# A change to a kernel

A Trainium2 kernel in raw Bass. Each change is traced through the code before it is run; then its result is given, and at the end why.

## The inputs

From the reference program:

~~~python
D_MODEL = 1024
BATCH = 1
SEQ = 512
DEPTH = 2
N_HEADS_A = 8
HEAD_DIM_A = 64
WIDTH_A = N_HEADS_A * HEAD_DIM_A
DILATED_PATTERNS = ((128, 1), (512, 4), (2048, 16))
N_POOL_GROUPS = 4
POOL_WINDOWS = (2, 4, 8, 16)
WIDTH_B = D_MODEL // 2
POOL_GROUP_DIM = WIDTH_B // N_POOL_GROUPS
MIX_WIDTH_EVEN = WIDTH_A + WIDTH_B
IN_WIDTH_EVEN = 3 * WIDTH_A + WIDTH_B
REL_BUCKETS = 32
REL_MAX_DISTANCE = 2048
N_HEADS_C = 4
INNER_C = 2 * D_MODEL
HEAD_DIM_C = INNER_C // N_HEADS_C
CONV_WIDTH = 4
QKV_BLOCK = 4
MLSTM_CHUNK = 64
D_FF = 256 * ((8 * D_MODEL // 3 + 255) // 256)
FFN_RESIDUAL = 0.5
RMS_EPS = 1e-6
N_EVEN = (DEPTH + 1) // 2
N_ODD = DEPTH // 2
kernel_name = 'hybrid_dilated_pool_mlstm_macaron'
~~~

The reference program's inputs, by name, type and shape:

~~~text
x: float32 [1, 512, 1024]
rel_bias: float32 [32, 8]
norm_gains: float32 [2, 3, 1024]
ffn_w_gate: float32 [2, 2, 1024, 2816]
ffn_w_up: float32 [2, 2, 1024, 2816]
ffn_w_down: float32 [2, 2, 2816, 1024]
ev_w_in: float32 [1, 1024, 2048]
ev_q_gain: float32 [1, 64]
ev_k_gain: float32 [1, 64]
ev_pool_w: float32 [1, 4, 128, 128]
ev_pool_scale: float32 [1, 512]
ev_w_out: float32 [1, 1024, 1024]
od_w_in: float32 [1, 1024, 4096]
od_conv_w: float32 [1, 4, 2048]
od_conv_b: float32 [1, 2048]
od_wq: float32 [1, 512, 4, 4]
od_wk: float32 [1, 512, 4, 4]
od_wv: float32 [1, 512, 4, 4]
od_w_gates: float32 [1, 6144, 8]
od_b_gates: float32 [1, 8]
od_skip: float32 [1, 2048]
od_out_gain: float32 [1, 2048]
od_w_out: float32 [1, 2048, 1024]
~~~

## The kernel

This version passes the check below. Parts that the changes do not touch are left out, as marked.

~~~python
import math
from contextlib import ExitStack
import numpy as np
import concourse.bass as bass
from concourse import mybir
F32 = mybir.dt.float32
F32R = mybir.dt.float32r
ACT = mybir.ActivationFunctionType
ALU = mybir.AluOpType
LOG_EXP = "natural_log_exp_and_others"
P = 128
T = 512
DM = 1024
KX = DM // P
# ... lines 15 to 19 left out
EPS = 1e-6
HA, EA = 8, 64
NG = 4
WINDOWS = (2, 4, 8, 16)
PAD = 16
# ... lines 25 to 28 left out
HC = 4
INNER = 2 * DM
CT = INNER // P
HT_ = CT // HC
EC = INNER // HC
TAPS = 4
TT = T // P
Q_FFN = (0, 19, 32, 57)
Q_EIN, Q_EOUT = 13, 17
Q_OIN, Q_OOUT = 45, 53
# ... lines 39 to 45 left out
TH_ = T // 2
# ... lines 47 to 49 left out
SPREAD = (4, 0, 5, 1, 6, 2, 7, 3)
C_NORM, C_CONV, C_CONVB, C_SKIP, C_GAIN, C_PSC, C_QG, C_KG, C_BG = 0, 48, 112, 128, 144, 160, 164, 165, 166
NPAR = 167
K_ID, K_ONE, K_HS, K_MASK, K_FIX, K_SEL, K_ROW = 0, 128, 256, 384, 416, 480, 516
NCST = 521
# ... lines 55 to 59 left out
def shape_constants():
# ... lines 61 to 89 left out
    pick = np.zeros((P, 8 * P), np.float32)
    for n, m in enumerate(SPREAD):
        for half in range(2):
# ... lines 93 to 104 stand in the diff
        items += [(h, name, c) for name, c in head_order(h) if name != "sum"]
    return {item: r for r, item in enumerate(items)}
def trunk(nc, xT, par_d, cst_d, hot_d, relb_d, w3_d, wgr_d, poolw_d, pick_d, gu_d, down_d, down2_d, ein_d, eout_d,
          oin_d, oout_d, skew_d, out_d):
    ctx = ExitStack()
    with ctx:
        def sb(name, shape, dt=F32):
            return ctx.enter_context(nc.sbuf_tensor(name, shape, dt))
        def sem(name):
            return ctx.enter_context(nc.semaphore(name))
        x0 = -(-nc.sbuf_base // 32) * 32
        X = sb("X", [P, KX, T])
        RSTD = sb("RSTD", [P, T])
        SQ = sb("SQ", [P, T])
        PAR = sb("PAR", [P, NPAR])
        CST = sb("CST", [P, NCST])
        W3 = sb("W3", [P, 5, CT, 4])
        WP = sb("WP", [P, 2 * CT, 2 * HC])
# ... lines 123 to 131 left out
        TB = T * 4
        ring0 = region("ring", 2 * SLOTS * KMAX * P * 4)
        xr0 = region("x_region", 16 * TB)
        hr0 = region("h_region", 16 * TB)
        e0 = region("mixer_region", 35 * TB)
        tmp0 = region("tmp_region", 8 * TB)
        def at(name, shape, base, offset, dt=F32):
            return nc.alloc_sbuf_tensor_at(name, shape, dt, offset=base + offset)
# ... lines 140 to 142 left out
        LO = [at(f"LO{s}", [P, KMAX * P], ring0, 2 * s * SB, F32R) for s in range(SLOTS)]
        HI = [at(f"HI{s}", [P, KMAX * P], ring0, (2 * s + 1) * SB, F32R) for s in range(SLOTS)]
        TMP = at("TMP", [P, 8, T], tmp0, 0)
        XHL = at("XHL", [P, 2, KX, T], xr0, 0, F32R)
        XH, XL = XHL[:, 0], XHL[:, 1]
        HH = at("HH", [P, 8, T], hr0, 0, F32R)
# ... lines 149 to 153 left out
        RB = at("RB", [P, P], hr0, 2 * TB, F32R)
        QK = at("QK", [P, 8, T], e0, 0)
        SQB = at("SQB", [P, 8, T], e0, 8 * TB)
# ... lines 157 to 159 left out
        WSUM = at("WSUM", [P, 2, PAD + T], e0, 24 * TB + NG * (PAD + T) * 4)
        POOLW = at("POOLW", [P, NG, P], e0, 31 * TB)
        ROWH = at("ROWH", [P, T], tmp0, 5 * TB, F32R)
        ROWL = at("ROWL", [P, T], tmp0, 6 * TB, F32R)
        PICK = at("PICK", [P, 8 * P], e0, 32 * TB)
        PICKR = at("PICKR", [P, 8 * P], e0, 32 * TB, F32R)
        WGR = at("WGR", [P, 3, CT, 4, 2 * HC], e0, 29 * TB)
# ... lines 167 to 173 stand in the diff
        YH = at("YH", [P, CT, T], e0, 0, F32R)
        YL = at("YL", [P, CT, T], e0, CT * TB, F32R)
        SZ = at("SZ", [P, CT, T], hr0, 0)
# ... lines 177 to 184 stand in the diff
        VH = at("VH", [P, CT, T], e0, 0, F32R)
# ... lines 186 to 195 stand in the diff
        BFHL = FORMS[:, :, 0, :].rearrange("p m (k i t) -> p m k i t", k=4, i=4)
        BF, BFL = BFHL[:, 0], BFHL[:, 1]
        ASL, ASH = (FORMS[:, m, 1, :].rearrange("p (b i c) -> p b i c", b=2, i=4) for m in range(2))
        BFR = at("BFR", [P, 4, 4, TH_], e0, 16 * TB)
        ASR = at("ASR", [P, 2, 4, T], e0, 8 * TB)
        MID = at("MID", [P, 6, TH_], e0, 32 * TB)
        MIDS = MID[:, 0:4, :].rearrange("p (m n) t -> p m n t", m=2)
        DRAW = at("DRAW", [P, KMAX * P], tmp0, 4 * TB)
        DLO = at("DLO", [P, KMAX * P], tmp0, 4 * TB, F32R)
# ... lines 205 to 210 left out
        ones = CST[:, K_ONE:K_ONE + P]
# ... lines 212 to 214 left out
        PS = [BANKS[:, b, :] for b in range(8)]
        AUX = PS[4]
        moved = [sem(f"moved{m}") for m in range(KX)]
# ... lines 218 to 232 left out
        mem_clear = sem("mem_clear")
# ... lines 234 to 241 left out
        tap0, conv_step, xc_ready, sz_ready, prep_ready = (
            sem(n) for n in ("tap0", "conv_step", "xc_ready", "sz_ready", "prep_ready"))
        gate_sum, gate_rows, fg_rows, fg_abs, log_rows = (
            sem(n) for n in ("gate_sum", "gate_rows", "fg_rows", "fg_abs", "log_rows"))
# ... lines 246 to 259 stand in the diff
            sem(n) for n in ("one_done", "five_done", "six_done", "seven_done"))
        one_copied, five_copied, six_copied, seven_copied, three_done = (
            sem(n) for n in ("one_copied", "five_copied", "six_copied", "seven_copied", "three_done"))
# ... lines 263 to 271 left out
        ITEM = core_items()
        PARTS = TT - 1
# ... lines 274 to 286 left out
        SPREAD_BANK = (4, 5, 6, 7, 5, 4, 6, 7)
        def mix_bank(m):
            return 5 - m % 2
        def read_out(eng, item):
# ... lines 291 to 296 stand in the diff
        def read_through(eng, item):
            for r in range(ITEM[item] - 2, ITEM[item] + 1):
# ... lines 299 to 332 left out
        block = ctx.enter_context(nc.Block())
        @block.sync
        def _(sp):
# ... lines 336 to 351 left out
            def block_ffn(f, q0, after):
# ... lines 353 to 367 left out
                for n in range(SLOTS, NU):
                    u = n if n < plain else n ^ 1
                    if n % 2 == 0 and n // 2 >= PLAIN[f] + 2:
# ... lines 371 to 376 stand in the diff
                    elif n % 2 and p == ALONE[f]:
                        load_early(p + 1)
# ... lines 379 to 387 left out
                if f == 0:
                    sp.wait_ge(early_done, EARLY)
                    for side in range(2):
# ... lines 391 to 396 stand in the diff
                    sp.dma_start(WGR[:].rearrange("p a c o n -> p (a c o n)"), wgr_d).then_inc(prep_in, 16)
                    keys = w3_d[:, 1].rearrange("(g m) c i -> g m (c i)", m=4)
                    for n in range(4):
                        sp.dma_start(WKR[:, n].rearrange("p c i -> p (c i)"),
                                     keys[:, n, :].unsqueeze(1).to_broadcast([P // 4, 4, 4 * CT])
# ... lines 402 to 405 left out
                        first_pairs(2)
            def projection(q0, n, src, after):
# ... lines 408 to 416 stand in the diff
                        sp.wait_ge(num_done, 5 * HC)
                    load(q0 + n, j, after[j])
            def core_rows(q):
                sp.wait_ge(rows_out, 16)
                for h in range(HC):
                    if h:
                        sp.wait_ge(wt_exp, TT * h)
                    sp.dma_start(TMP[:, 6, :], head_rows(h, 0)).then_inc(max_in, 16)
                    if h == HC - 1:
                        sp.wait_ge(item_done, ITEM[(h - 1, "s", TT - 1)] + 1)
                        for c in range(HT_):
                            sp.dma_start(X[:, 2 * c:2 * c + 2, :],
                                         out_d[:, 2 * c:2 * c + 2, :]).then_inc(moved[c], 16)
                    if h:
                        sp.wait_ge(den_ready, h)
                    sp.dma_start(TMP[:, 7, :], head_rows(h, 1)).then_inc(floor_in, 16)
                sp.wait_ge(item_done, ITEM[(HC - 1, "s", TT - 1)] + 1)
            def x_tile(m):
                sp.dma_start(X[:, m, :], xT[:, m, :]).then_inc(moved[m], 16)
# ... lines 436 to 489 left out
        def _(pe):
            def unit(q, j, kt, hi, lo, order=None, ready=None, bank=None):
                bank = j if bank is None else bank
# ... lines 493 to 495 left out
            def products(j, bank, order, n0, n1, hi, lo, ready=None):
                for n in range(n0, n1):
# ... lines 498 to 503 left out
                    last = pe.matmul(PS[bank][:], LO[j][:, c], hi(k), start=False, stop=(n == len(order) - 1))
# ... lines 505 to 554 left out
            def block_ffn(f, q0, r):
                base = 4 * q0
                def product(out, w_hi, w_lo, tokens, fresh=True, shares=False):
                    for k in range(4):
# ... lines 559 to 563 left out
                        last = pe.matmul(out, w_lo[:, c], both[:, 0, :], start=False, stop=(k == 3),
# ... lines 565 to 665 left out
            def even_mixer():
# ... lines 667 to 723 left out
                def turn_values(m):
# ... lines 725 to 729 left out
                    for j in range(TT):
                        last = pe.transpose(PS[4][:, j * P:j * P + P], SQB[:, 4 + m, j * P:j * P + P], ident)
# ... lines 732 to 740 left out
                def half_product(n, m, bank, k0, k1, first):
                    slot, col = n % SLOTS, m % 2 * 4 * P
                    for k in range(k0, k1):
# ... lines 744 to 746 left out
                        last = pe.matmul(PS[bank][:], LO[slot][:, c], HH[:, first + k, :], start=False, stop=(k == 3))
# ... lines 748 to 778 left out
                def turn(st):
                    _, i = STEPS[st]
                    for half in range(2):
# ... lines 782 to 785 left out
                        for j in range(i + 1):
                            last = pe.transpose(PS[2 + half][:, j * P:j * P + P],
                                                TMP[:, 2 * (st % 2) + half, j * P:j * P + P], ident)
                        last.then_inc(pt_done, 1)
                def values(st):
# ... lines 791 to 800 left out
                    for j in range(i + 1):
                        for half in range(2):
                            head = 2 * hp + half
                            last = pe.matmul(PS[6 + hp % 2][EA * half:EA * half + EA, i * P:i * P + P],
# ... lines 805 to 832 left out
            def odd_mixer():
# ... lines 834 to 836 left out
                def bank(item):
                    r = ITEM[item]
                    if r >= 3:
                        pe.wait_ge(item_read[r % 3], r // 3)
                    return PS[5 + r % 3]
                for u in range(4, 2 * CT):
                    unit(q0 + u // 4, u % 4, KX, xh, xl)
                    m, z = u - GATE_UNIT, u - CT
                    if 0 <= m < CT and m % 4 == 3:
                        if m == 3:
                            pe.wait_ge(prep_ready, 2)
                        pe.wait_ge(xc_ready, m + 1)
                        for n in (m - 2, m):
                            for g, (tokens, tile) in enumerate(((XC, n - 1), (XC, n), (XM, n - 1), (XM, n))):
                                last = pe.matmul(AUX[32 * g:32 * g + 2 * HC, :], WP[:, g // 2 * CT + tile, :],
                                                 tokens[:, tile, :], start=(n == 1), stop=(n == CT - 1))
                        last.then_inc(gate_sum, 1)
                    if z == 9:
                        pe.wait_ge(gate_rows, 4)
                        pe.matmul(PS[5][0:32 + HC, :], CST[:, K_SEL:K_SEL + 32 + HC], TMP[:, 2, :], start=True,
                                  stop=True).then_inc(fg_rows, 1)
                    if z == 12:
                        pe.wait_ge(a_rows, 1)
                        for j in range(TT):
                            last = pe.transpose(PS[6][:, HC * j:HC * j + HC], TMP[0:HC, 4, j * P:j * P + P],
# ... lines 862 to 880 stand in the diff
                        last = pe.matmul(ps[:, j * P:j * P + P], XM[:, HT_ * h + c, j * P:j * P + P],
                                         (BD if h % 2 else BD0)[:, c, :], start=True, stop=True)
                    last.then_inc(item_done, 1)
                def score(h, j):
                    if j == 0:
                        read_through(pe, (h, "q", HT_ - 1))
                    ps, tile = bank((h, "s", j)), slice(j * P, j * P + P)
                    for c in range(HT_):
                        if j == TT - 1:
                            last = pe.matmul(ps[:, 0:P], XC[:, HT_ * h + c, tile], QT[:, c, :],
                                             start=(c == 0), stop=(c == HT_ - 1))
                            continue
                        keys, qh, ql = KEYS[h % 2][:, c, :, tile], QH[:, c, j * P:], QL[:, c, j * P:]
                        pe.matmul(ps[:, 0:T - P * j], keys[:, 0], qh, start=(c == 0), stop=False)
                        pe.matmul(ps[:, 0:T - P * j], keys[:, 0], ql, start=False, stop=False)
# ... lines 896 to 902 stand in the diff
                        elif name == "v":
                            value(h, c)
                        elif name == "sum":
# ... lines 906 to 908 left out
                    if h == 0:
                        pe.wait_ge(bank_free, 4 * Q_OOUT + 4)
                    one = SELR[:, HC:HC + 1].to_broadcast([P, P])
                    for j in range(PARTS):
                        pe.wait_ge(ptl_ready, PARTS * h + j + 1)
                        pth, ptl = PTH[:, PO[j]:PO[j + 1]], PTL[:, PO[j]:PO[j + 1]]
                        keys = slice(j * P, j * P + P)
                        for c in range(HT_):
                            if h and j == 0:
                                pe.wait_ge(num_read, HT_ * (h - 1) + c + 1)
# ... lines 919 to 953 left out
        def _(act):
            steps = [0]
            def link(ins):
                steps[0] += 1
                ins.then_inc(scalar_step, 1)
                act.wait_ge(scalar_step, steps[0])
            def split_hi(q, j, kt):
                act.wait_ge(weights_in[j], 16 * (q + 1))
                act.activation(HI[j][:, 0:kt * P], RAW[j][:, 0:kt * P], ACT.Copy).then_inc(hi_ready, 1)
# ... lines 963 to 989 left out
            def form_inputs(f, a):
# ... lines 991 to 994 left out
                act.activation(MID[:, 2:4, :], X[:, 4 + a, :].rearrange("p (h t) -> p h t", h=2), ACT.Copy,
                               scale=par(gain + 4 + a)).then_inc(form_in, 1)
# ... lines 997 to 1165 left out
            def even_mixer():
# ... lines 1167 to 1219 left out
                for st in range(NS + 1):
# ... lines 1221 to 1233 left out
                    if st in POOL_AT:
                        g = POOL_AT[st]
                        act.wait_ge(pool_mm, g + 1)
                        act.activation(HH[:, 4 + g, :], PS[7][:], ACT.Copy, scale=par(C_PSC + g)).then_inc(pool_hi, 1)
# ... lines 1238 to 1248 left out
            def odd_mixer():
                def silu_conv(c):
                    act.wait_ge(conv_step, 3 * c + 3)
# ... lines 1252 to 1258 stand in the diff
                                       bias=PAR[rows, C_BG:C_BG + 1]).then_inc(gate_rows, 1)
                def log_sigmoid():
                    act.preload_act_table_set(LOG_EXP)
                    act.wait_ge(fg_rows, 1)
                    act.activation(TMP[0:HC, 3, :], PS[5][32:32 + HC, :], ACT.Abs).then_inc(fg_abs, 1)
                    act.wait_ge(fg_abs, 1)
                    link(act.activation(TMP[0:HC, 3, :], TMP[0:HC, 3, :], ACT.Exp, scale=-1.0))
                    act.activation(TMP[0:HC, 3, :], TMP[0:HC, 3, :], ACT.Ln, bias=ones[0:HC, 0:1]).then_inc(log_rows, 1)
                def keys_high_part(i):
                    n = (i + HT_) % CT
                    if i < CT:
                        act.wait_ge(xc_ready, n + 1)
                        act.wait_ge(moved[n % HT_], X_OUT + 16 * (i // HT_))
                        act.activation(KEYS[0][:, n % HT_, 0, :], XC[:, n, :], ACT.Copy).then_inc(high_made, 1)
                def keys_out(i):
                    if 1 <= i <= CT - HT_:
                        act.wait_ge(low_made, START + i)
                        act.dma_start(keys_d[i - 1].bitcast(F32), KEYS[0][:, (i - 1) % HT_].bitcast(F32)).then_inc(moved[(i - 1) % HT_], 16)
                def query_high_part(h, c):
                    r = ITEM[(h, "q", c)]
                    act.wait_ge(item_done, r + 1)
                    act.activation(QH[:, c, :], PS[5 + r % 3][:], ACT.Copy).then_inc(high_made, 1)
                    act.activation(QT[:, c, :], PS[5 + r % 3][:, T - P:], ACT.Copy).then_inc(high_made, 1)
                for lq in range(8):
                    for j in range(SLOTS):
# ... lines 1284 to 1303 left out
                        if c == CT + 10:
# ... lines 1305 to 1307 left out
                            act.dma_start(skew_d[0:HC, 0:2, 0:T], TMP[0:HC, 2:4, :]).then_inc(rows_out, 16)
                def y_high(h, c):
                    if h >= 0:
                        act.wait_ge(y_ready, HT_ * h + c + 1)
                        act.activation(YH[:, HT_ * h + c, :], XC[:, HT_ * h + c, :], ACT.Copy).then_inc(yh_ready, 1)
                def root(h):
                    if h >= 0:
                        act.wait_ge(factor_ready, h + 1)
                        link(act.activation(RSTD[:], RSTD[:], ACT.Ln))
                        act.activation(RSTD[:], RSTD[:], ACT.Exp, scale=-0.5).then_inc(tstd_ready, 1)
# ... lines 1318 to 1330 stand in the diff
                    act.activation(VH[:, HT_ * h + c, 0:T - P], PS[5 + r % 3][:, 0:T - P], ACT.Copy).then_inc(vh_ready, 1)
                    act.activation(VLAST[:, c, :], PS[5 + r % 3][:, T - P:], ACT.Copy).then_inc(vh_ready, 1)
# ... lines 1333 to 1335 left out
                def weight(h, j):
                    if h and j:
                        act.wait_ge(key_sum, (TT - 1) * (h - 1) + j)
                        if j == TT - 1:
                            act.wait_ge(num_done, 5 * h - 1)
                    elif h:
                        act.wait_ge(sum_low, h)
                    act.activation(WT[j], TMP[:, 6, j * P:], ACT.Exp, scale=-1.0,
                                   bias=ACOL[:, j, h:h + 1]).then_inc(wt_exp, 1)
                def product_high(h, j):
# ... lines 1346 to 1389 stand in the diff
                for lq in range(4):
                    for j in range(SLOTS):
                        residual_tile(Q_OOUT + lq, j, 5 if lq >= 2 else None, 4 * (lq % 2) + j)
                        split_hi(Q_OOUT + lq + 1, j, 8)
# ... lines 1394 to 1405 left out
            def start_tile(m):
                act.wait_ge(moved[m], 16)
# ... lines 1408 to 1434 left out
        def _(dve):
            steps = [0]
            def link(ins):
                steps[0] += 1
                ins.then_inc(vector_step, 1)
                dve.wait_ge(vector_step, steps[0])
            def split_lo(q, j, kt):
                dve.wait_ge(hi_ready, 4 * q + j + 1)
                dve.tensor_tensor(LO[j][:, 0:kt * P], RAW[j][:, 0:kt * P], HI[j][:, 0:kt * P].bitcast(F32),
                                  ALU.subtract).then_inc(lo_ready, 1)
# ... lines 1445 to 1494 left out
            def block_ffn(f, q0, r, after):
# ... lines 1496 to 1517 left out
                def gate(p):
                    if p < PLAIN[f]:
                        src = PS[plain_bank(f, 2 * p)]
                        dve.wait_ge(unit_done, base + 2 * p + 1)
                    else:
                        src = PS[block_banks(p)[1]]
                        dve.wait_ge(gate_added, block_count(f, p) + 1)
                    dve.tensor_tensor(GT[:, p % 2, :], src[:], RSTD[:], ALU.mult).then_inc(bank_free, 1)
                def up(p):
                    dve.wait_ge(sr_ready, 22 * f + p + 1)
                    if p < PLAIN[f]:
                        src = PS[plain_bank(f, 2 * p + 1)]
                        dve.wait_ge(unit_done, base + 2 * p + 2)
                    else:
                        src = PS[block_banks(p)[0]]
# ... lines 1533 to 1707 left out
            def even_mixer():
# ... lines 1709 to 1719 left out
                low = RB[P // 2:, :].rearrange("p (h r) -> p h r", h=HA)
# ... lines 1721 to 1803 left out
            def odd_mixer():
# ... lines 1805 to 1812 left out
                def keys_low_part(i):
                    n = (i + HT_) % CT
                    dve.wait_ge(high_made, START + i + 1)
                    keys = KEYS[0][:, n % HT_]
# ... lines 1817 to 1848 left out
                def item(h, name, c):
                    r = ITEM[(h, name, c)]
                    dve.wait_ge(item_done, r + 1)
                    return PS[5 + r % 3], item_read[r % 3]
                def squares(h, n):
# ... lines 1854 to 1865 stand in the diff
                    dve.scalar_tensor_tensor(RSTD[:], PS[4][:], 1.0 / EC, RSTD[:], ALU.mult,
                                             ALU.add).then_inc(factor_ready, 1)
                def scale_numerator(h, c):
                    if c == 0:
                        dve.wait_ge(tstd_ready, h + 1)
                    if h:
                        dve.wait_ge(y_pre, HT_ * (h - 1) + c + 1)
                    dve.scalar_tensor_tensor(TMP[:, 2 + c, :], PS[c][:], par(C_GAIN + HT_ * h + c), RSTD[:],
                                             ALU.mult, ALU.mult).then_inc(num_read, 1)
                def add_skip(h, c):
                    ch = HT_ * h + c
                    dve.wait_ge(num_read, ch + 1)
                    dve.scalar_tensor_tensor(XC[:, ch, :], XC[:, ch, :], par(C_SKIP + ch), TMP[:, 2 + c, :],
                                             ALU.mult, ALU.add).then_inc(y_pre, 1)
                def value_low(h, c):
                    ps, read = item(h, "v", c)
                    dve.wait_ge(vh_ready, 2 * (HT_ * h + c) + 2)
                    dve.tensor_tensor(VL[:, c, 0:T - P], ps[:, 0:T - P], VH[:, HT_ * h + c, 0:T - P].bitcast(F32),
                                      ALU.subtract).then_inc(read, 1)
                def query_low(h, c):
                    ps, read = item(h, "q", c)
                    dve.wait_ge(high_made, START + CT + 2 * (HT_ * h + c) + 2)
                    dve.tensor_tensor(QL[:, c, :], ps[:], QH[:, c, :].bitcast(F32), ALU.subtract).then_inc(read, 1)
                def weighted(h, j):
                    dve.wait_ge(wt_ready, TT * h + j + 1)
                    ps, read = item(h, "s", j)
                    dve.tensor_tensor(WT[j], ps[:, 0:T - P * j], WT[j], ALU.mult).then_inc(read, 1)
# ... lines 1893 to 1896 left out
                def add_keys(h, j):
                    if j > 1:
                        dve.wait_ge(key_sum, (TT - 1) * h + j - 1)
                    else:
                        dve.wait_ge(ptl_ready, PARTS * h + 1)
                    dve.wait_ge(item_read[ITEM[(h, "s", j)] % 3], ITEM[(h, "s", j)] // 3 + 1)
                    dve.tensor_tensor(WT[0][:, j * P:], WT[0][:, j * P:], WT[j], ALU.add).then_inc(key_sum, 1)
                def sum_low_part(h):
                    dve.wait_ge(sum_high, h + 1)
                    dve.tensor_tensor(SUML[:], WT[0], SUMH[:].bitcast(F32), ALU.subtract).then_inc(sum_low, 1)
# ... lines 1907 to 1911 left out
                for c in range(1, HT_):
                    value_low(0, c)
                weighted(0, 0)
                for j in range(1, TT):
                    weighted_low(0, j - 1)
                    weighted(0, j)
                for j in range(1, TT):
# ... lines 1919 to 1945 stand in the diff
                    for j in range(1, TT):
# ... lines 1947 to 1961 stand in the diff
                    residual_add(Q_OOUT + lq, j, 4 * (lq % 2) + j, 1.0, OUT_BANKS[j] if lq == 0 else None)
                    if lq >= 2:
                        new_x_tile(5, 4 * (lq % 2) + j)
                    split_lo(Q_OOUT + lq + 1, j, 8)
                    if lq >= 2:
                        forms_behind(3, 4 * (lq % 2) + j)
                dve.wait_ge(moved[0], X_BACK)
# ... lines 1969 to 2015 left out
        def _(pool):
            steps = [0]
            def link(ins):
                steps[0] += 1
                ins.then_inc(pool_step, 1)
                pool.wait_ge(pool_step, steps[0])
# ... lines 2022 to 2050 left out
            def pool_group(g):
                pool.wait_ge(bank_free, N_EIN + 8 + g + 5)
                x = U[:, g, :]
                width, src = 1, x
                for n in range(g + 1):
                    dst = WSUM[:, n % 2, :]
                    add = pool.tensor_tensor(dst[:, PAD:], src[:, PAD:], src[:, PAD - width:PAD + T - width], ALU.add)
                    width, src = 2 * width, dst
                    if n < g or g == 3:
                        link(add)
                    else:
                        add.then_inc(window_sum, 1)
# ... lines 2063 to 2065 left out
                else:
                    link(pool.tensor_scalar(mean, mean, 1.0 / WINDOWS[g], None, ALU.mult))
                link(pool.tensor_tensor(mean[:, 0:16], mean[:, 0:16], CST[:, K_FIX + 16 * g:K_FIX + 16 * g + 16],
                                        ALU.mult))
                pool.tensor_tensor(x[:, PAD:], mean, x[:, PAD:], ALU.subtract).then_inc(diff_ready, 1)
                pool.wait_ge(diff_ready, g + 1)
            def gate_weights():
                pool.wait_ge(prep_in, 64)
                flat = [CT, 4, 2 * HC]
                for t in range(3):
                    last = pool.tensor_tensor(WGR[:, t], WGR[:, t], W3[:, t].unsqueeze(3).to_broadcast([P] + flat),
                                              ALU.mult)
                link(last)
                link(pool.tensor_tensor(WGR[:, 0], WGR[:, 0], WGR[:, 1], ALU.add))
                for n, t in enumerate((0, 2)):
                    out = WP[:, n * CT:(n + 1) * CT, :]
                    link(pool.tensor_tensor(out, WGR[:, t, :, 0, :], WGR[:, t, :, 1, :], ALU.add))
                    link(pool.tensor_tensor(out, out, WGR[:, t, :, 2, :], ALU.add))
                    pool.tensor_tensor(out, out, WGR[:, t, :, 3, :], ALU.add).then_inc(prep_ready, 1)
            def joined_weights():
                pool.wait_ge(prep_in, 128)
                queries = W3[:, 0].unsqueeze(1).to_broadcast([P, 4, CT, 4])
                link(pool.tensor_tensor(QKP[:], WKR[:], queries, ALU.mult))
                for i in (0, 2):
                    last = pool.tensor_tensor(QKP[:, :, :, i], QKP[:, :, :, i], QKP[:, :, :, i + 1], ALU.add)
                link(last)
                link(pool.tensor_tensor(QKP[:, :, :, 0], QKP[:, :, :, 0], QKP[:, :, :, 2], ALU.add))
# ... lines 2093 to 2108 stand in the diff
                    pool.wait_ge(item_done, ITEM[(h - 2, "s", TT - 1)] + 1)
                for c in range(HT_):
                    if h == 1:
                        pool.wait_ge(unit_done, 4 * Q_OOUT - SLOTS + c // 2 + 1)
                        pool.wait_ge(moved[c], X_OUT + 16)
                    pool.dma_start(KEYS[h % 2][:, c], keys_d[HT_ * (h - 1) + c]).then_inc(keys_in, 16)
            def gated(h, c):
                n = HT_ * h + c
                if c == 0:
                    pool.wait_ge(den_ready, min(h + 1, HC - 1) + 1)
                pool.wait_ge(y_pre, n + 1)
                pool.wait_ge(sz_ready, n + 1)
                pool.tensor_tensor(XC[:, n, :], XC[:, n, :], SZ[:, n, :], ALU.mult).then_inc(y_ready, 1)
            def y_low(h, c):
                n = HT_ * h + c
                pool.wait_ge(yh_ready, n + 1)
                pool.tensor_tensor(YL[:, n, :], XC[:, n, :], YH[:, n, :].bitcast(F32),
                                   ALU.subtract).then_inc(yl_ready, 1)
            def causal(h, j):
                pool.wait_ge(wt_exp, TT * h + j + 1)
# ... lines 2129 to 2134 stand in the diff
            for g in range(NG):
                pool_group(g)
            for n in range(N_POOL, N_POOL + 8):
# ... lines 2138 to 2147 left out
            pool.memset(TMP[:, 2, :], 0.0).then_inc(mem_clear, 1)
            block_diagonals(0)
            keys_back(1)
            for h in range(HC):
                if h + 1 < HC:
                    block_diagonals(h + 1)
                for c in range(HT_ if h >= 2 else 0):
                    gated(h - 2, c)
                for j in range(TT):
                    causal(h, j)
                    if h >= 2:
                        y_low(h - 2, j)
                if h + 2 < HC:
                    keys_back(h + 2)
            for h in (HC - 2, HC - 1):
                for c in range(HT_):
                    gated(h, c)
                for c in range(HT_):
                    y_low(h, c)
            for m in range(KX):
                square_tile(5, m)
            block_ffn(3, None)
def tiles(w):
    i, o = w.shape
    return w.reshape(i // P, P, o // P, P).transpose(2, 1, 0, 3).reshape(o // P, P, (i // P) * P)
def lay_out(a):
# ... lines 2174 to 2195 left out
    blocks = [a[n][0] for n in ("od_wq", "od_wk", "od_wv")] + [a[n][0].transpose(0, 2, 1) for n in ("od_wq", "od_wk")]
# ... lines 2197 to 2216 left out
~~~

## The check

Each version is built for the chip and then run in the instruction-level simulator with its race detector on. The run must end, and the outputs must be finite and agree with the reference within bounds. A version can fail by a data race, a semaphore race, a deadlock, NaN or inf, wrong values, a read of memory that it has not written, or a refusal by the build. The simulator fills memory that was never written with NaN and refuses most reads of bytes that still belong to an earlier tile. The race detector takes semaphore waits and drains, with what follows from them, as order. Queue order serves between TensorE's matmuls and transposes, except in the row-tile case below; on another engine it does not order a compute instruction's write after an earlier compute instruction's read, whatever the distance. It also counts as data races, when nothing orders them, two engines on one PSUM bank and 32-partition quadrant, reads included; two matmuls from different row tiles of one tiling mode into one bank and quadrant; and two Pool instructions in which different Q7 cores both read or both write the same 16 partitions, the cores being counted from each operand's start partition. A wait on an engine's compute instruction covers its earlier compute instructions. Most reads of SBUF or PSUM bytes last written under another tensor's name are refused, padding included.

## Change 1, to the kernel above

~~~diff
--- before.py
+++ after.py
@@ -93,12 +93,9 @@
             pick[32 * (n % 4) + 2 * m + half, m * P + 64 * half:m * P + 64 * half + 64] = 1
     return c, hot, pick
 def head_order(h):
-    start = [("q", 0), ("q", 1), ("v", 0), ("q", 2), ("q", 3), ("v", 1)]
-    if h == 0:
-        middle = [("v", 2), ("v", 3), ("s", 0), ("s", 1)]
-    else:
-        middle = [("sum", 0), ("v", 2), ("s", 0), ("v", 3), ("s", 1)]
-    return start + middle + [("s", 2), ("s", 3)]
+    start = [("q", 0), ("q", 1), ("v", 0), ("q", 2), ("q", 3), ("v", 1), ("v", 2), ("s", 0)]
+    middle = [("sum", 0), ("v", 3)] if h else [("v", 3)]
+    return start + middle + [("s", 1), ("s", 2), ("s", 3)]
 def core_items():
     items = []
     for h in range(HC):
@@ -167,7 +164,7 @@
         XM = at("XM", [P, CT, T], e0, 0)
         XC = at("XC", [P, CT, T], e0, CT * TB)
         AMH0 = at("AMH0", [P, HT_, P], e0, 2 * CT * TB, F32R)
-        AML = at("AML", [P, HT_, P], e0, (2 * CT + 2) * TB, F32R)
+        AML0 = at("AML0", [P, HT_, P], e0, (2 * CT + 2) * TB, F32R)
         BD0 = at("BD0", [P, HT_, P], e0, (2 * CT + 1) * TB)
         WKR = at("WKR", [P, 4, CT, 4], e0, (2 * CT + 2) * TB)
         QKP = at("QKP", [P, 4, CT, 4], e0, (2 * CT + 2) * TB + TB // 2)
@@ -177,8 +174,10 @@
         QH = at("QH", [P, HT_, T], xr0, 0, F32R)
         QL = at("QL", [P, HT_, T], ring0, 4 * SB, F32R)
         QT = at("QT", [P, HT_, P], xr0, 13 * TB)
+        ZERO = at("ZERO", [P, T], e0, 31 * TB)
         KEYS = [at("KEYS0", [P, HT_, 2, T], x0, 0, F32R), at("KEYS1", [P, HT_, 2, T], ring0, 0, F32R)]
         AMH1 = at("AMH1", [P, HT_, P], xr0, 4 * TB, F32R)
+        AML1 = at("AML1", [P, HT_, P], xr0, 15 * TB, F32R)
         PO = [0] + [sum(T - P * i for i in range(j)) for j in range(1, TT + 1)]
         PTL = at("PTL", [P, PO[TT]], xr0, 5 * TB, F32R)
         PTH = at("PTH", [P, PO[TT]], xr0, 8 * TB, F32R)
@@ -186,10 +185,8 @@
         VL = at("VL", [P, HT_, T], ring0, 6 * SB, F32R)
         VLAST = at("VLAST", [P, HT_, T], ring0, 6 * SB)[:, :, T - P:]
         BD = at("BD", [P, HT_, P], xr0, 12 * TB)
-        SQX = at("SQX", [P, T], xr0, 15 * TB)
         SUMH = at("SUMH", [P, T], xr0, 13 * TB, F32R)
         SUML = at("SUML", [P, T], xr0, 14 * TB, F32R)
-        SQY = at("SQY", [P, T], xr0, 21 * TB // 2)
         WT2 = at("WT2", [P, 2 * P], xr0, 15 * TB // 2)
         WT = [TMP[:, 0, :], TMP[:, 1, 0:3 * P], WT2[:], TMP[:, 1, 3 * P:T]]
         FORMS = at("FORMS", [P, 2, 2, 16 * TH_], e0, 0, F32R)
@@ -246,14 +243,14 @@
         a_rows, m_rows, rows_out, max_in, floor_in, sel_ready, a_turned, acol_ready = (
             sem(n) for n in ("a_rows", "m_rows", "rows_out", "max_in", "floor_in", "sel_ready", "a_turned",
                              "acol_ready"))
-        bd_ready, item_done = sem("bd_ready"), sem("item_done")
+        blocks_in, item_done = sem("blocks_in"), sem("item_done")
         item_read = [sem(f"item_read{b}") for b in range(3)]
         keys_in = sem("keys_in")
         key_sum, sum_high, sum_low = sem("key_sum"), sem("sum_high"), sem("sum_low")
         wt_exp, wt_ready = sem("wt_exp"), sem("wt_ready")
         vh_ready, pth_ready, ptl_ready = sem("vh_ready"), sem("pth_ready"), sem("ptl_ready")
-        num_done, den_abs, num_sq, ssq_step, tstd_ready, num_read = (
-            sem(n) for n in ("num_done", "den_abs", "num_sq", "ssq_step", "tstd_ready", "num_read"))
+        num_done, den_max, num_sq, ssq_step, tstd_ready, num_read = (
+            sem(n) for n in ("num_done", "den_max", "num_sq", "ssq_step", "tstd_ready", "num_read"))
         column_sum, factor_ready, den_ready = sem("column_sum"), sem("factor_ready"), sem("den_ready")
         y_pre, y_ready, yh_ready, yl_ready = (sem(n) for n in ("y_pre", "y_ready", "yh_ready", "yl_ready"))
         one_done, five_done, six_done, seven_done = (
@@ -291,6 +288,15 @@
             r = ITEM[item]
             eng.wait_ge(item_read[r % 3], r // 3 + 1)
         keys_d = nc.dram_tensor("keys_dram", (CT - HT_, P, 2, T), F32R, kind="Internal").ap()
+        ROW = CT * P
+        STEP = 4 * ROW + 4
+        blocks_d = nc.dram_tensor("blocks_dram", (3, 3 * ROW + P // 4 * STEP), F32R, kind="Internal").ap()
+        zeros_out, diagonals_out = moved[4], moved[5]
+        def blocks(t):
+            return blocks_d[t, 0:P * ROW].rearrange("(p c z) -> p c z", c=CT, z=P)
+        def diagonals(t, i):
+            groups = blocks_d[t, i * ROW:i * ROW + P // 4 * STEP].rearrange("(g z) -> g z", z=STEP)
+            return groups[:, 0:ROW].rearrange("g (c z) -> g c z", z=P)[:, :, 0:4]
         X_OUT, X_BACK, START = 32, 96, 2
         def head_rows(h, n):
             return skew_d[h, n, 0:T].unsqueeze(0).to_broadcast([P, T])
@@ -371,6 +377,11 @@
                         sp.wait_ge(seven_done, block_count(f, n // 2 - 2) + 1)
                         load_pair(f, n // 2)
                     load(q0 + n // 4, n % 4, gu_d[f, u])
+                    if f == 0 and n in (7, 15, 23):
+                        sp.wait_ge(mem_clear, 2)
+                        sp.dma_start(blocks(n // 8).bitcast(F32).rearrange("p c z -> p (c z)")
+                                     .rearrange("p (n z) -> p n z", z=T),
+                                     ZERO[:].unsqueeze(1).to_broadcast([P, ROW // T, T])).then_inc(zeros_out, 16)
                     p = n // 2 - 1
                     if n == plain + 1:
                         load_early(PLAIN[f])
@@ -391,6 +402,7 @@
                         rows = slice(P // 2 * side, P // 2 * side + P // 2)
                         sp.dma_start(RELB[rows, :], relb_d[0:P // 2]).then_inc(hot_in, 16)
                         sp.dma_start(HOT[rows, :], hot_d[0:P // 2]).then_inc(hot_in, 16)
+                    sp.wait_ge(zeros_out, 64)
                     sp.dma_start(PICK[:], pick_d).then_inc(prep_in, 16)
                     sp.dma_start(POOLW[:], poolw_d).then_inc(prep_in, 16)
                 if f == 2:
@@ -408,9 +420,14 @@
                 sp.wait_ge(bank_free, 4 * q0 + 4)
                 for c in range(HT_):
                     sp.dma_start(out_d[:, 2 * c:2 * c + 2, :], X[:, 2 * c:2 * c + 2, :]).then_inc(moved[c], 16)
-                with sp.Fori(1, n) as i:
+                for i in range(1, n):
                     for j in range(SLOTS):
                         load(q0 + i, j, src[i * 4 + j])
+                    if i == 3:
+                        sp.wait_ge(prep_ready, 3)
+                        for t in range(3):
+                            for r in range(4):
+                                sp.dma_start(diagonals(t, r).bitcast(F32), W3[r::4, t]).then_inc(diagonals_out, 16)
                 core_rows(q0 + n)
                 for j in range(SLOTS):
                     if j == 3:
@@ -862,19 +879,20 @@
                                                 ident[0:HC, 0:HC])
                         last.then_inc(a_turned, 1)
                 def mean_square(h):
-                    pe.wait_ge(den_abs, h + 1)
+                    pe.wait_ge(den_max, h + 1)
                     pe.wait_ge(ssq_step, 3 * h + 3)
-                    pe.matmul(PS[4][:], ones, SQ[:], start=True, stop=True).then_inc(column_sum, 1)
+                    pe.matmul(PS[4][:], ones, TMP[:, 2, :], start=True, stop=True).then_inc(column_sum, 1)
                 pe.wait_ge(acol_ready, 1)
                 def query(h, c):
-                    ps, keys, high = bank((h, "q", c)), KEYS[h % 2][:, c], AMH1 if h % 2 else AMH0
+                    ps, keys = bank((h, "q", c)), KEYS[h % 2][:, c]
+                    high, low = (AMH1, AML1) if h % 2 else (AMH0, AML0)
                     if h:
                         pe.wait_ge(keys_in, 16 * HT_ * h)
                     else:
                         pe.wait_ge(low_made, START + CT - HT_ + c + 1)
                     pe.matmul(ps[:], high[:, c, :], keys[:, 0, :], start=True, stop=False)
                     pe.matmul(ps[:], high[:, c, :], keys[:, 1, :], start=False, stop=False)
-                    pe.matmul(ps[:], AML[:, c, :], keys[:, 0, :], start=False, stop=True).then_inc(item_done, 1)
+                    pe.matmul(ps[:], low[:, c, :], keys[:, 0, :], start=False, stop=True).then_inc(item_done, 1)
                 def value(h, c):
                     ps = bank((h, "v", c))
                     for j in range(TT):
@@ -896,7 +914,7 @@
                         last = pe.matmul(ps[:, 0:T - P * j], keys[:, 1], qh, start=False, stop=(c == HT_ - 1))
                     last.then_inc(item_done, 1)
                 for h in range(HC):
-                    pe.wait_ge(bd_ready, h + 1)
+                    pe.wait_ge(blocks_in, 48 * (h + 1))
                     for name, c in head_order(h):
                         if name == "q":
                             query(h, c)
@@ -1252,7 +1270,7 @@
                     act.activation(XC[:, c, :], XC[:, c, :], ACT.Silu).then_inc(xc_ready, 1)
                 def gates():
                     act.wait_ge(gate_sum, CT // 4)
-                    act.wait_ge(mem_clear, 2)
+                    act.wait_ge(mem_clear, 3)
                     for g in range(4):
                         rows = slice(32 * g, 32 * g + 2 * HC)
                         act.activation(TMP[rows, 2, :], AUX[rows, :], ACT.Identity,
@@ -1318,13 +1336,13 @@
                 def square_numerator(h, c):
                     if h >= 0:
                         act.wait_ge(num_done, 5 * h + c + 1)
-                        if c == 3:
-                            act.wait_ge(ssq_step, 3 * h + 1)
-                        act.activation((SQ[:], SQX[:], SQY[:], SQX[:])[c], PS[c][:], ACT.Square).then_inc(num_sq, 1)
+                        if h:
+                            act.wait_ge(y_pre, HT_ * (h - 1) + c + 1)
+                        act.activation(TMP[:, 2 + c, :], PS[c][:], ACT.Square).then_inc(num_sq, 1)
                 def denominator(h):
                     if h >= 0:
-                        act.wait_ge(num_done, 5 * h + 5)
-                        act.activation(RSTD[:], PS[4][:], ACT.Abs).then_inc(den_abs, 1)
+                        act.wait_ge(den_max, h + 1)
+                        act.activation(RSTD[:], RSTD[:], ACT.Square, scale=EPS ** 0.5).then_inc(den_ready, 1)
                 def value_high(h, c):
                     r = ITEM[(h, "v", c)]
                     act.wait_ge(item_done, r + 1)
@@ -1346,44 +1364,45 @@
                     read_out(act, (h, "s", j))
                     act.activation(PTH[:, PO[j]:PO[j + 1]], WT[j], ACT.Copy).then_inc(pth_ready, 1)
                 for h in range(HC):
-                    for c in range(HT_):
-                        square_numerator(h - 1, c)
                     query_high_part(h, 0)
                     query_high_part(h, 1)
                     value_high(h, 0)
+                    query_high_part(h, 2)
+                    square_numerator(h - 1, 0)
+                    query_high_part(h, 3)
+                    value_high(h, 1)
+                    square_numerator(h - 1, 1)
+                    square_numerator(h - 1, 2)
+                    value_high(h, 2)
+                    square_numerator(h - 1, 3)
                     denominator(h - 1)
-                    query_high_part(h, 2)
-                    query_high_part(h, 3)
+                    if h == 0:
+                        act.preload_act_table_set(LOG_EXP)
                     act.wait_ge(max_in, 16 * (h + 1))
-                    value_high(h, 1)
-                    root(h - 1)
-                    value_high(h, 2)
-                    if h == 0:
-                        value_high(h, 3)
-                        act.preload_act_table_set(LOG_EXP)
-                    y_high(h - 2, 0)
                     weight(h, 0)
                     weight(h, 1)
+                    y_high(h - 2, 0)
+                    root(h - 1)
+                    value_high(h, 3)
+                    product_high(h, 0)
+                    weight(h, 2)
                     y_high(h - 2, 1)
-                    if h:
-                        value_high(h, 3)
-                    weight(h, 2)
+                    weight(h, 3)
                     y_high(h - 2, 2)
-                    product_high(h, 0)
-                    weight(h, 3)
+                    product_high(h, 1)
                     y_high(h - 2, 3)
-                    for j in range(1, PARTS):
-                        product_high(h, j)
+                    product_high(h, 2)
+                    if h == HC - 1:
+                        split_hi(Q_OOUT, 0, 8)
                     sum_high_part(h)
-                split_hi(Q_OOUT, 0, 8)
                 split_hi(Q_OOUT, 1, 8)
                 for c in range(HT_):
                     square_numerator(HC - 1, c)
-                split_hi(Q_OOUT, 2, 8)
                 denominator(HC - 1)
                 y_high(HC - 2, 0)
                 y_high(HC - 2, 1)
                 root(HC - 1)
+                split_hi(Q_OOUT, 2, 8)
                 y_high(HC - 2, 2)
                 y_high(HC - 2, 3)
                 split_hi(Q_OOUT, 3, 8)
@@ -1854,12 +1873,12 @@
                     dve.wait_ge(num_sq, 4 * h + n + 2)
                     if n:
                         dve.wait_ge(ssq_step, 3 * h + n)
-                    dve.tensor_tensor(SQ[:], SQ[:], (SQX[:], SQY[:], SQX[:])[n], ALU.add).then_inc(ssq_step, 1)
+                    dve.tensor_tensor(TMP[:, 2, :], TMP[:, 2, :], TMP[:, 3 + n, :], ALU.add).then_inc(ssq_step, 1)
                 def denominator(h):
-                    dve.wait_ge(den_abs, h + 1)
+                    dve.wait_ge(num_done, 5 * h + 5)
                     dve.wait_ge(floor_in, 16 * (h + 1))
-                    link(dve.tensor_tensor(RSTD[:], RSTD[:], TMP[:, 7, :], ALU.max))
-                    dve.scalar_tensor_tensor(RSTD[:], RSTD[:], EPS, RSTD[:], ALU.mult, ALU.mult).then_inc(den_ready, 1)
+                    link(dve.tensor_tensor(RSTD[:], PS[4][:], TMP[:, 7, :], ALU.max))
+                    dve.scalar_tensor_tensor(RSTD[:], PS[4][:], -1.0, RSTD[:], ALU.mult, ALU.max).then_inc(den_max, 1)
                 def head_factor(h):
                     dve.wait_ge(den_ready, h + 1)
                     dve.wait_ge(column_sum, h + 1)
@@ -1919,27 +1938,27 @@
                     add_keys(0, j)
                 sum_low_part(0)
                 for h in range(1, HC):
-                    squares(h - 1, 0)
                     query_low(h, 0)
                     query_low(h, 1)
                     value_low(h, 0)
+                    denominator(h - 1)
+                    query_low(h, 2)
+                    query_low(h, 3)
+                    value_low(h, 1)
+                    squares(h - 1, 0)
+                    value_low(h, 2)
                     squares(h - 1, 1)
-                    query_low(h, 2)
                     squares(h - 1, 2)
-                    query_low(h, 3)
-                    denominator(h - 1)
-                    value_low(h, 1)
+                    weighted(h, 0)
                     head_factor(h - 1)
-                    value_low(h, 2)
-                    weighted(h, 0)
                     value_low(h, 3)
-                    scale_numerator(h - 1, 0)
                     weighted_low(h, 0)
                     weighted(h, 1)
+                    scale_numerator(h - 1, 0)
                     scale_numerator(h - 1, 1)
-                    scale_numerator(h - 1, 2)
                     weighted_low(h, 1)
                     weighted(h, 2)
+                    scale_numerator(h - 1, 2)
                     scale_numerator(h - 1, 3)
                     weighted_low(h, 2)
                     weighted(h, 3)
@@ -1947,15 +1966,16 @@
                         add_keys(h, j)
                     add_skip(h - 1, 0)
                     sum_low_part(h)
+                    if h == HC - 1:
+                        split_lo(Q_OOUT, 0, 8)
                     for c in range(1, HT_):
                         add_skip(h - 1, c)
-                split_lo(Q_OOUT, 0, 8)
                 split_lo(Q_OOUT, 1, 8)
+                denominator(HC - 1)
                 for n in range(3):
                     squares(HC - 1, n)
+                head_factor(HC - 1)
                 split_lo(Q_OOUT, 2, 8)
-                denominator(HC - 1)
-                head_factor(HC - 1)
                 def out_tile(lq, j):
                     if lq < 2:
                         dve.wait_ge(moved[PAIRED[4 * lq + j] // 2], X_BACK)
@@ -2093,16 +2113,16 @@
                 high = W3[:, 0].bitcast(F32R)
                 link(pool.tensor_scalar(W3[:, 3].rearrange("p c n -> p n c"), QKP[:, :, :, 0], EC ** -0.5, None, ALU.mult))
                 link(pool.tensor_copy(high, W3[:, 3]))
-                link(pool.tensor_tensor(W3[:, 1], W3[:, 3], high.bitcast(F32), ALU.subtract))
+                pool.tensor_tensor(W3[:, 1], W3[:, 3], high.bitcast(F32), ALU.subtract).then_inc(prep_ready, 1)
             def block_diagonals(h):
-                if h:
-                    pool.wait_ge(item_done, ITEM[(h - 1, "q", HT_ - 1)] + 1)
-                mask = CST[:, K_MASK:K_MASK + 32].unsqueeze(1).unsqueeze(3).to_broadcast([P, HT_, 32, 4])
-                for t, block in zip((0, 1, 2), (AMH1, AML, BD) if h % 2 else (AMH0, AML, BD0)):
-                    w = W3[:, t, HT_ * h:HT_ * h + HT_, :].unsqueeze(2).to_broadcast([P, HT_, 32, 4])
-                    out = block[:].rearrange("p c (g o) -> p c g o", g=32)
-                    last = pool.tensor_tensor(out, w, mask, ALU.mult)
-                last.then_inc(bd_ready, 1)
+                if h == 0:
+                    pool.wait_ge(diagonals_out, 16 + 16 * 12)
+                else:
+                    pool.wait_ge(blocks_in, 48 * h)
+                    pool.wait_ge(item_done, ITEM[(h - 2, "v", HT_ - 1) if h > 1 else (0, "q", 0)] + 1)
+                for t, block in zip((0, 1, 2), (AMH1, AML1, BD) if h % 2 else (AMH0, AML0, BD0)):
+                    src = blocks(t)[:, HT_ * h:HT_ * h + HT_, :]
+                    pool.dma_start(block[:], src if t < 2 else src.bitcast(F32)).then_inc(blocks_in, 16)
             def keys_back(h):
                 if h > 1:
                     pool.wait_ge(keys_in, 16 * HT_ * (h - 1))
@@ -2129,6 +2149,7 @@
                 pool.affine_select(WT[j][:, 0:P], WT[j][:, 0:P], pattern=[[1, P]], compare_op=ALU.is_ge, fill=0.0,
                                    base=0, channel_multiplier=-1).then_inc(wt_ready, 1)
             pool.memset(HH[:, 0, :].bitcast(F32), 1.0).then_inc(mem_clear, 1)
+            pool.memset(ZERO[:], 0.0).then_inc(mem_clear, 1)
             block_ffn(0, 1)
             pool.memset(U[:, :, 0:PAD], 0.0)
             link(pool.memset(WSUM[:, :, 0:PAD], 0.0))
~~~

### Trace

1. Hunks in order.
 - `head_order`: ("s",0) follows ("v",2); "sum" and ("v",3) come after it.
 - AML becomes AML0 (e0+34TB) and AML1 (x_region+15TB). ZERO is new at e0+31TB. SQX and SQY go.
 - Semaphores: bd_ready becomes blocks_in, den_abs becomes den_max. `zeros_out, diagonals_out = moved[4], moved[5]`. New DRAM tensor blocks_d.
 - SP: three zero fills in FFN 0, a wait for 64 before PICK, twelve diagonal stores at i == 3, a Python loop in place of Fori.
 - PE: low operand chosen by parity, blocks_in waits, mean_square reads TMP[:,2].
 - Act and DVE: squares move to TMP[:,2..5], |den| moves to DVE, order changes, `split_hi`/`split_lo` of slot 0 move.
 - Pool: W3[:,1] increments prep_ready, blocks come by DMA, a second memset raises mem_clear.

2. DRAM geometry. ROW = 2048, STEP = 8196, row length 6144+32*8196 = 268416. `diagonals(t,i)` for group g starts at i*2048+g*8196 = (4g+i)*2048+4g, so partition p=4g+i gets columns 4g..4g+3 of each 128 block, which is the block diagonal. Its last slice ends inside the row. `blocks` covers 262144. Shapes [32,16,4] agree with `W3[r::4, t]`. The zero fill is [128,4,512] on both sides.

3. Counts. moved[4]: 16 from x_tile and 3*16 is 64, as SP waits. moved[5]: 16+12*16 = 208, as Pool waits. The printed X_OUT and X_BACK waits use moved[0..3]. mem_clear is HH 1, ZERO 2, TMP[:,2] 3, and `gates` now waits 3. prep_ready: two in `gate_weights`, one in `joined_weights`, so 3; PE's wait for 2 is still met by the first two. Could SP hang there? `joined_weights` waits prep_in 128, whose printed sources are issued in FFN 0 and FFN 2, before `projection`. Some of those loads, and Pool's call site, are left out.

4. blocks_in. Head h adds 48, and Pool waits 48*h before issuing the next three, so PE's 48*(h+1) has one source. Buffers alternate by parity, and `ITEM[(h - 2, "v", HT_ - 1)]` is the last use of the earlier BD and follows its queries on PE. AML0 lands on WKR/QKP, whose Pool reads are linked. AML1 occupies 15..16TB, clear of SUML at 14..15TB. The F32R loads are issued from Pool, and the Trainium skill's DMA page puts casts on SWDGE only, so that engine is right.

5. Denominator. DVE computes max(den, floor), links, then max(-den, that): one PSUM operand each. Act squares with scale sqrt(EPS), giving EPS*d*d. Does the RSTD write overtake earlier reads by `scale_numerator`? num_done 5h+5 follows PE's `num_read` waits, so it is ordered. PE's write of PS[4] waits den_max.

6. Squares in TMP. Act's write of TMP[:,2+c] waits y_pre of the earlier head, covering `add_skip`. DVE's later scale into the same bytes waits tstd_ready, behind factor_ready, column_sum and PE's read. For head 0, max_in follows SP's wait for rows_out, which covers the DMA out of TMP[2:4].

7. Could the reorder deadlock? PE for h >= 1 runs q0 q1 v0 q2 q3 v1 v2 s0 sum v3. Three lines are left out after `elif name == "sum"`; if they hold `mean_square(h - 1)`, it needs den_max and three ssq_step. DVE supplies these before `head_factor`, and of PE's items weighted(h,0) needs only s0, which precedes sum. Act does root after y_high(h-2,0), which needs Pool's gated and den_ready h, already given. Pool's y_low(h-2,0) precedes causal(h,1), and y_high(h-2,0) follows weight(h,1) on Act, so no printed cycle. The denominator matmul itself is not printed. `split_hi(Q_OOUT, 0, 8)` before the last sum needs SP's wait on item ("s",3) of head 3, not the sum.

8. ZERO's bytes. FORMS is [P,2,2,16*256] at e0: 16384 words, 32TB. m=1, second half, is ASH at 24..32TB, viewed `(b i c)` with 2, 4, 512, so ASH[:,1,3,:] is exactly ZERO's 31..32TB. Who separates them? Memset against the zero DMA: `sp.wait_ge(mem_clear, 2)`. ZERO reads against POOLW: `sp.wait_ge(zeros_out, 64)`. ASH against ZERO: the diff adds no other wait on zeros_out.

9. Does FFN 0 use ASH? `block_ffn` is common to all f: pairs from PLAIN[f] on take `load_pair`/`load_early`, and `if f == 0: sp.wait_ge(early_done, EARLY)` suggests such pairs run there. The value PLAIN[0] and the lines writing ASH are left out. If they run, the ZERO read by DMA at n = 23 has its own increment on moved[4], and an ASH writer whose waits reach only loads issued before that DMA does not learn of it. That would be a write after an unordered read. If a write precedes n = 23, ZERO would instead be read under another name's bytes.

10. Weighing. Counts, geometry and the head pipeline hold as far as printed. The open place is ZERO inside FORMS during FFN 0, with only SP waiting for its reads. The forecast is a data race between the zero-fill DMA's read and the ASH write, moderately held, because PLAIN[0] is not printed and a purely plain FFN 0 would remove it.

Verdict before the run: it fails with a data race (chance of passing: 46 in 100).

### Result

The version read memory that it had not written, or went out of bounds.

~~~text
RuntimeError: Attempt to read data for sbuf tensor ZERO_91 (id: 65) accessed memory that's potentially conflicting with
  - FORMS_105 (line 136, 
~~~

## Trying a fix

Steps 8 and 9 found it: the refused read is a fill's read of `ZERO_91`, whose bytes `FORMS_105` overlaps at 31..32TB. The message is cut and names no fill. The repair can supply zeros outside that region; row 16 of `pick_d` is zero and needs no SBUF.

~~~diff
--- before.py
+++ after.py
@@ -175,5 +175,4 @@
         QL = at("QL", [P, HT_, T], ring0, 4 * SB, F32R)
         QT = at("QT", [P, HT_, P], xr0, 13 * TB)
-        ZERO = at("ZERO", [P, T], e0, 31 * TB)
         KEYS = [at("KEYS0", [P, HT_, 2, T], x0, 0, F32R), at("KEYS1", [P, HT_, 2, T], ring0, 0, F32R)]
         AMH1 = at("AMH1", [P, HT_, P], xr0, 4 * TB, F32R)
@@ -379,8 +378,7 @@
                     load(q0 + n // 4, n % 4, gu_d[f, u])
                     if f == 0 and n in (7, 15, 23):
-                        sp.wait_ge(mem_clear, 2)
+                        zeros = pick_d[16].unsqueeze(0).unsqueeze(1).to_broadcast([P, ROW // (8 * P), 8 * P])
                         sp.dma_start(blocks(n // 8).bitcast(F32).rearrange("p c z -> p (c z)")
-                                     .rearrange("p (n z) -> p n z", z=T),
-                                     ZERO[:].unsqueeze(1).to_broadcast([P, ROW // T, T])).then_inc(zeros_out, 16)
+                                     .rearrange("p (n z) -> p n z", z=8 * P), zeros).then_inc(zeros_out, 16)
                     p = n // 2 - 1
                     if n == plain + 1:
@@ -1271,5 +1269,5 @@
                 def gates():
                     act.wait_ge(gate_sum, CT // 4)
-                    act.wait_ge(mem_clear, 3)
+                    act.wait_ge(mem_clear, 2)
                     for g in range(4):
                         rows = slice(32 * g, 32 * g + 2 * HC)
@@ -2150,5 +2148,4 @@
                                    base=0, channel_multiplier=-1).then_inc(wt_ready, 1)
             pool.memset(HH[:, 0, :].bitcast(F32), 1.0).then_inc(mem_clear, 1)
-            pool.memset(ZERO[:], 0.0).then_inc(mem_clear, 1)
             block_ffn(0, 1)
             pool.memset(U[:, :, 0:PAD], 0.0)
~~~

`pick` is set only in rows 32 * (n % 4) + 0..15, so row 16 holds 1024 zeros, and both sides of the fill are [128, 2, 1024]. No SBUF tile is read. `mem_clear` returns to two increments, and the wait for 64 still orders fills before the diagonal stores. The risks are a different layout of `pick_d` in left-out lines, and a later fault in the reordered core that the early stop hid. A pass is somewhat more likely than not. Chance of passing: 62 in 100.

The patched version passed the check.

The run confirms that the fills no longer meet `FORMS` and that the outputs agree; the patched version was not run on a chip. The patch cures the fault and gives up no part of the change. That row 16 of `pick_d` is zero rested on left-out lines between `pick` and the input. `sp.wait_ge(zeros_out, 64)` no longer guards `POOLW`'s bytes; it still puts the fills before the diagonal stores, and could stand just ahead of those.

## Why change 1 failed

The deciding rule is the check's: most reads of SBUF or PSUM bytes last written under another tensor's name are refused, and the fill's read of ZERO was one of them. `sp.wait_ge(mem_clear, 2)` orders only the clearing before the fills. Before the change no zero tile was parked there: Pool built the block diagonals by multiplying `W3` with the `K_MASK` columns.

A chip would be harmed (not run): form values would go into `blocks_d` as off-diagonal entries, and queries or values would be wrong, depending on which fill read them.

The trace in hindsight. Step 9 even wrote "If a write precedes n = 23, ZERO would instead be read under another name's bytes". Step 10 then ranked the opposite order first, "a data race between the zero-fill DMA's read and the ASH write", without weighing the two orders.

The printed code favours the stale read: ZERO is written once, before `block_ffn(0, 1)`, while its last use is issued only after the 24th unit load. Nothing printed holds the form writers back until then, since the only printed wait for the fills is SP's `sp.wait_ge(zeros_out, 64)`, ahead of the PICK and POOLW loads. The exact order depends on unprinted writers, but a long life inside a scratch region already made the stale read the leading candidate.

The race of step 9 concerns the same overlap; the patched version lacks it, because its fills read `pick_d` and no SBUF tile. The other counts, such as 268416 words per row and 64 and 208 on `moved[4]` and `moved[5]`, hold.

To carry over. When a constant is parked in a fixed-address scratch region, add up every tensor over those bytes between its one write and its last read. If another tensor is written there meanwhile, weigh a stale read under the other name before a race.
